# A change to a kernel

A Trainium2 kernel in raw Bass. Each change is traced through the code before it is run; then its result is given, and at the end why.

## The inputs

From the reference program:

~~~python
D_MODEL = 1024
BATCH = 1
SEQ = 1024
DEPTH = 1
N_BRANCHES = 4
BRANCH_WIDTH = D_MODEL // 4
RMS_EPS = 1e-6
CONV_WIDTH = 4
GLA_HEADS = 4
GLA_DV = BRANCH_WIDTH // GLA_HEADS
GLA_DK = GLA_DV // 2
GLA_RANK = 16
GLA_GATE_NORM = 16.0
GLA_CHUNK = 64
GLA_QK_W = GLA_HEADS * GLA_DK
GLA_V_W = GLA_HEADS * GLA_DV
LRU_WIDTH = BRANCH_WIDTH
LRU_BLOCKS = 4
LRU_C = 8.0
DIFF_HEADS = 4
DIFF_DV = BRANCH_WIDTH // DIFF_HEADS
DIFF_DH = DIFF_DV // 2
DIFF_QK_W = DIFF_HEADS * 2 * DIFF_DH
DIFF_V_W = DIFF_HEADS * DIFF_DV
Q_BLOCK = 128
GDN_HEADS = 4
GDN_DK = BRANCH_WIDTH // GDN_HEADS
GDN_DV = BRANCH_WIDTH // GDN_HEADS
GDN_CHUNK = 64
GDN_QK_W = GDN_HEADS * GDN_DK
GDN_V_W = GDN_HEADS * GDN_DV
IN_SPLITS = (GLA_QK_W, GLA_QK_W, GLA_V_W, GLA_V_W, 2 * GLA_RANK,
             LRU_WIDTH, LRU_WIDTH,
             DIFF_QK_W, DIFF_QK_W, DIFF_V_W,
             2 * GDN_QK_W + GDN_V_W, GDN_V_W, 4 * GDN_HEADS)
D_IN = sum(IN_SPLITS)
MEM_LEN = 256
XATTN_HEADS = 4
TOP_K = 2
~~~

The reference program's inputs, by name, type and shape:

~~~text
x: float32 [1, 1024, 1024]
mem: float32 [1, 256, 1024]
mix_norm: float32 [1, 1024]
w_in: float32 [1, 1024, 3120]
gla_lr_up: float32 [1, 2, 16, 128]
gla_lr_bias: float32 [1, 2, 128]
gla_norm: float32 [1, 64]
lru_conv_w: float32 [1, 4, 256]
lru_conv_b: float32 [1, 256]
lru_w_a: float32 [1, 2, 4, 64, 64]
lru_b_a: float32 [1, 2, 256]
lru_w_x: float32 [1, 2, 4, 64, 64]
lru_b_x: float32 [1, 2, 256]
lru_lambda: float32 [1, 2, 256]
diff_lq1: float32 [1, 32]
diff_lk1: float32 [1, 32]
diff_lq2: float32 [1, 32]
diff_lk2: float32 [1, 32]
diff_norm: float32 [1, 64]
gdn_conv_w: float32 [1, 4, 768]
gdn_a_log: float32 [1, 2, 4]
gdn_dt_bias: float32 [1, 2, 4]
gdn_norm: float32 [1, 64]
merge_w: float32 [1, 4, 1024, 1024]
merge_b: float32 [1, 4, 1024]
branch_up: float32 [1, 4, 256, 1024]
mix_out: float32 [1, 1024, 1024]
xattn_norm: float32 [1, 1024]
mem_norm: float32 [1, 1024]
xattn_wq: float32 [1, 1024, 1024]
xattn_wkv: float32 [1, 1024, 2048]
xattn_wo: float32 [1, 1024, 1024]
moe_norm: float32 [1, 1024]
moe_w_group: float32 [1, 1024, 4]
moe_b_group: float32 [1, 4]
moe_w_expert: float32 [1, 1024, 32]
moe_b_expert: float32 [1, 32]
moe_w1: float32 [1, 32, 1024, 512]
moe_w3: float32 [1, 32, 1024, 512]
moe_w2: float32 [1, 32, 512, 1024]
final_norm: float32 [1024]
~~~

## The kernel

This version passes the check below. Parts that the changes do not touch are left out, as marked.

~~~python
import math
from contextlib import ExitStack
import concourse.bass as bass
from concourse import mybir
P = 128
T = 1024
D = 1024
KT = D // P
TT = T // P
NH = 4
WS = 256.0
GSCALE = 1 / 16
# ... lines 13 to 49 left out
    def mark(self, *key):
        self.n += 1
        assert key not in self.found, (self.name, key)
        self.found[key] = self.n
        return self.sem, 1
    def at(self, *key):
        if self.known is None:
            return self.sem, 1
        return self.sem, self.known[self.name][key]
    def last(self):
        return self.sem, self.n
def plan_panels(A):
# ... lines 62 to 64 left out
    def add(name, parts, groups):
        nk = max(k0 + s.shape[1] for s, k0, c0 in parts)
        panels.append(dict(name=name, parts=parts, nk=nk, groups=groups))
# ... lines 68 to 70 left out
    def tm(name):
# ... lines 72 to 74 left out
    def merge(i):
        mw = kview(A["merge_w"][i])
        up = kview(A["branch_up"][i])
        for q in range(4):
            add(f"merge{i}{q}", [(mw[:, :, q * 256:q * 256 + 256], 0, 0), (up[:, :, q * 256:q * 256 + 256], KT, 0)],
                [(kind, i, 2 * q + jt, half) for jt in range(2) for half in range(2) for kind in ("gate", "up")])
# ... lines 81 to 110 left out
def plan_schedule(panels):
    order = []
    at = [0]
# ... lines 114 to 118 left out
    def dense(*names, between=()):
        parts = []
        for n in names:
            i = index[n]
            assert i == at[0], (n, panels[at[0]]["name"])
            at[0] += 1
            groups = panels[i]["groups"]
            total = sum(parts_of(k) for k in groups)
            chunks = panels[i + 1]["nk"] // 2 if i + 1 < len(panels) else 0
            made = p = 0
            for g, kind in enumerate(groups):
                for part in range(parts_of(kind)):
                    steps = []
                    while made < chunks and made * total * 3 <= p * chunks * 4:
                        steps.append(("conv", i + 1, made))
                        made += 1
                    steps.append(("mm", i, g, part))
                    p += 1
                    if part == parts_of(kind) - 1:
                        steps.append(("evac", i, g))
                    parts.append(steps)
            parts[-1].extend(("conv", i + 1, j) for j in range(made, chunks))
        for step in between:
            if step is not None:
                order.append(step)
            elif parts:
                order.extend(parts.pop(0))
        for steps in parts:
            order.extend(steps)
    def spread(steps, names):
        total = sum(parts_of(k) for n in names for k in panels[index[n]]["groups"])
        mixed, put = [], 0
        for j, step in enumerate(steps):
            mixed.append(step)
            while put < total * (j + 1) // len(steps):
                mixed.append(None)
                put += 1
        return mixed
    def norm(which, n):
        order.append(("norm_stats", which, n))
        for tt in range(n):
            order.append(("norm_tile", which, tt))
    merge = lambda i: [f"merge{i}{q}" for q in range(4)]
    norm("x", TT)
    conv_all(0)
    dense("lx", "lg")
    order.append(("lru_pre",))
    lru = [("lru_dir", d, t) for d in range(2) for t in range(2)] + [("lru_fin",)]
    lru = [x for step in lru for x in [step] + [None] * 8]
    dense("glr_nba", "gqk", "gv", between=lru)
    gla = []
    for d in range(2):
        for name in ("pre", "sp", "scan", "exp", "mul", "kt"):
            gla += [("gla_" + name, d)] + [None] * (3 if name != "kt" else 0)
        gla += [("gla_s", d, 0)]
# ... lines 174 to 195 stand in the diff
    order.append(("merged_pair",))
    dense(*[f"mix{q}" for q in range(4)])
    norm("mem", 2)
    dense(*[f"wk{q}" for q in range(4)], *[f"wv{q}" for q in range(4)])
    norm("x1", TT)
    dense(*[f"wq{q}" for q in range(4)])
    order.extend(("xattn", g) for g in range(2 * NH))
    dense(*[f"wo{q}" for q in range(4)])
    order.append(("norm_stats", "x2", TT))
    for tt in range(TT):
        order.append(("norm_tile", "x2", tt))
        if tt:
            order.append(("router", tt - 1))
    order.append(("router", TT - 1))
    return order
def build(nc, A, out, known):
# ... lines 212 to 214 left out
    gid, chunk0, nchunk = {}, {}, 0
    for i, p in enumerate(panels):
        chunk0[i] = nchunk
        nchunk += p["nk"] // 2
        for g in range(len(p["groups"])):
            gid[i, g] = len(gid)
    last_group = {i: gid[i, len(p["groups"]) - 1] for i, p in enumerate(panels)}
    kind_of = [k for p in panels for k in p["groups"]]
    with ExitStack() as ctx:
        def sem(name):
            return ctx.enter_context(nc.semaphore(name))
        def counter(name):
            if name not in counters:
                counters[name] = Counter(sem(name), name, known)
            return counters[name]
        SB = ctx.enter_context(nc.sbuf_tensor("arena", [P, 52992], F32))
        PS = ctx.enter_context(nc.psum_tensor("psum", [P, 8, 512], F32))
        def f32(off, *shape):
            n = 1
            for s in shape:
                n *= s
            v = SB[:, off:off + n]
            if len(shape) == 2:
                v = v.rearrange("p (a b) -> p a b", b=shape[1])
            if len(shape) == 3:
                v = v.rearrange("p (a b c) -> p a b c", b=shape[1], c=shape[2])
            return v
# ... lines 242 to 251 left out
        at = [0]
# ... lines 253 to 261 left out
        H = (f16(take(4096), KT, T), f16(take(4096), KT, T))
# ... lines 263 to 270 left out
        SG = [f32(SG_OFF + 512 * s, 512) for s in range(4)]
        gain_row = f32(SG_OFF, D)
        BR = take(0)
# ... lines 274 to 290 left out
        MEMT = (f16(MG_OFF, KT, 256), f16(MG_OFF + 1024, KT, 256))
        MEM = f32(MG_OFF + 2048, 2, D)
        XK = (f16(MG_OFF + 4096, KT, 256), f16(MG_OFF + 5120, KT, 256))
        XV = (f16(MG_OFF + 6144, 2, D), f16(MG_OFF + 7168, 2, D))
        H2 = H
        XQ = MP
        XO = H
        XP = [f32(YP_OFF + 1024 * s, 4, 256) for s in range(2)]
        XPT = [(f16(YP_OFF + 2048 + 1024 * s, 2, 512), f16(YP_OFF + 2560 + 1024 * s, 2, 512)) for s in range(2)]
        o = BR
        LXP = SB[:, o:o + 2056].rearrange("p (a b) -> p a b", b=1028)
        LU = f32(o + 2056, 2, T)
        LG_ = f32(o + 4104, 2, T)
        LHS = f32(o + 6152, 2, T)
        LR_, LI_, LA_, LTH, LM, LXI, LH1 = (f32(o + 8200 + 1024 * j, T) for j in range(7))
        LW = f32(MG_OFF, 8, P)
        GQK = f32(BR, 2, T)
        TA, TB, TC = (f32(BR + 2048 + 1024 * j, T) for j in range(3))
# ... lines 309 to 311 left out
        QBD = f32(BR + 8192, NH, T)
        GOGT = f32(BR + 8192, TT, 256)
        GTMP = f32(BR + 8192 + 2048, TT, 256)
        QT_ = f32(BR + 12288, T)
        KTM = f32(BR + 13312, TT, P)
        GSM = f32(BR + 14336, TT, 256)
        GLRT = f32(BR + 16384, T)
        GVT = f32(BR + 17408, TT, 256)
        LRUP = scol(256)
        g_em, g_ee, g_eem, g_mid, g_end = (scol(TT) for _ in range(5))
        DQT = f32(BR, 2, T)
        DKT = f32(BR + 2048, 2, T)
        DVT = f32(BR + 4096, TT, 256)
        DO = f32(BR + 6144, TT, 256)
        DW = f32(BR + 8192, 1920)
        DWH = f32(BR + 10112, 1920)
# ... lines 328 to 334 stand in the diff
        d_rl = [scol(2) for _ in range(2)]
        d_c = [scol(1) for _ in range(2)]
        NQ = f32(BR, 2, T)
        NK = f32(BR + 2048, 2, T)
        NKT = f32(BR + 4096, TT, 256)
        NVT = f32(BR + 6144, TT, 256)
        NO = f32(BR + 8192, TT, 256)
        NS = [f32(BR + 10240 + 256 * d, 2, P) for d in range(2)]
        NKB = [f32(BR + 10752 + 512 * d, NH, P) for d in range(2)]
        UN = BR + 11776
        NLT = [f32(UN + 3840 * d, NH, P) for d in range(2)]
        NQT = [f32(UN + 3840 * d + 512, NH, P) for d in range(2)]
        NX = [f32(UN + 3840 * d + 1024, NH, P) for d in range(2)]
        NZ_ = [f32(UN + 3840 * d + 1536, NH, P) for d in range(2)]
        NY = [f32(UN + 3840 * d + 2048, NH, P) for d in range(2)]
        NKE = [f32(UN + 3840 * d + 2560, 2, P) for d in range(2)]
        NKD = [f32(UN + 3840 * d + 2816, 2, P) for d in range(2)]
# ... lines 352 to 358 stand in the diff
        NTMP = f32(UN + 2048, TT, 256)
        assert UN + 7680 <= 52992, UN
        NBA_ = scol(128)
        n_beta = scol(64)
        n_la = scol(64)
        n_t = [scol(64) for _ in range(4)]
        n_eg = scol(192)
        n_cd = scol(32)
        n_al = scol(8)
        BETA = n_beta.rearrange("p (d c h) -> p d c h", d=2, c=TT)
        LAd = n_la.rearrange("p (d c h) -> p d c h", d=2, c=TT)
        EG = n_eg.rearrange("p (k d c h) -> p k d c h", k=3, d=2, c=TT)
        CD = n_cd.rearrange("p (d c t) -> p d c t", d=2, c=TT)
        FIN = {
            "gla": dict(o=GO, gate=GOGT, tmp=GTMP, row=R_GLAN, scale=1.0, y=1),
            "diff": dict(o=DO, gate=None, tmp=DTMP, row=R_DIFFN, scale=0.8, y=0),
            "gdn": dict(o=NO, gate=NZT, tmp=NTMP, row=R_GDNN, scale=1.0, y=1),
# ... lines 376 to 401 left out
        H3 = f32(BR, KT, T)
# ... lines 403 to 421 left out
        def bc(ap, *shape):
            return ap.broadcast_to(list(shape))
        def heads(ap):
            return bc(ap.unsqueeze(2), P, NH, 64)
        def over(ap, n=NH):
            return bc(ap.unsqueeze(1), P, n, P)
# ... lines 428 to 525 left out
        def _(pe):
            for step in schedule:
                what = step[0]
                if what == "mm":
# ... lines 530 to 535 left out
                    if part == 0 and kind[0] == "up":
                        pe.wait_ge(*counter("vec_fin").at("y", kind[1]))
# ... lines 538 to 558 left out
                elif what == "norm_tile":
# ... lines 560 to 566 left out
                    elif which == "mem":
                        pe.wait_ge(*counter("vec_fin").at("y", 3))
# ... lines 569 to 572 left out
                    for k in range(KT):
                        tr = nc.tensor.transpose(PS[:, 2 + 2 * (tt % 2) + k // 4, (k % 4) * P:(k % 4) * P + P],
                                                 XH[tt % 2][:, k * P:k * P + P], ident)
                    tr.then_inc(*q.mark(which, "tr", tt))
# ... lines 577 to 613 left out
                elif what == "gla_s":
# ... lines 615 to 617 left out
                    cs = slice(c * P, c * P + P)
# ... lines 619 to 634 left out
                elif what == "gla_o":
# ... lines 636 to 638 left out
                    cs = slice(c * P, c * P + P)
# ... lines 640 to 651 left out
                elif what == "fin_tr":
# ... lines 653 to 655 left out
                    for ft in range(2):
                        for c in range(TT):
                            tr = nc.tensor.transpose(PS[:, 2 + 2 * ft + c // 4, (c % 4) * P:(c % 4) * P + P],
                                                     FIN[br]["o"][:, c, ft * P:ft * P + P], ident)
                        tr.then_inc(*q.mark("tr", br, ft))
                elif what == "diff_qk":
# ... lines 662 to 664 left out
                    if u == 0:
                        pe.wait_ge(*counter("act_evac").at(g_of["dv", 3]))
                        pe.wait_ge(*counter("vec_fin").at("y", 0))
# ... lines 668 to 675 left out
                elif what == "diff_tr":
# ... lines 677 to 684 left out
                    for k in range(4):
                        tr = nc.tensor.transpose(PS[:, 6, k * P:k * P + P], DS[u % 2][:, 0, (4 * r + k) * P:(4 * r + k + 1) * P], ident)
                    tr.then_inc(*q.mark("tr", u, r))
# ... lines 688 to 698 left out
                elif what == "gdn_conv":
                    s = step[1]
                    q, v, a = counter("pe_gdn"), counter("vec_gdnp"), counter("act_gdnp")
                    dst = {"nq": NQ, "nk": NK, "nv": NVF}[s]
                    if s != "nv":
                        pe.wait_ge(*counter("vec_fin").at("y", 2))
                        pe.wait_ge(*a.at("sq", s))
                        if s == "nk":
                            pe.wait_ge(*a.at("ln", "nq", 3))
# ... lines 708 to 710 left out
                    if s != "nq":
                        pe.wait_ge(*(v.at("norm", "nk") if s == "nk" else a.at("silu", "nv")))
                        for j in range(4):
                            pe.wait_ge(*(a.at("ln", "nk", j) if s == "nk" else a.at("tm", "nk", j)))
                            for cc in range(2):
                                for t in range(2):
                                    c = 2 * j + cc
                                    tr = nc.tensor.transpose(PS[:, 2 + j, cc * 256 + t * P:cc * 256 + t * P + P],
                                                             dst[:, t, c * P:c * P + P], ident)
                            tr.then_inc(*q.mark("tm", s, j))
                elif what == "gdn_scal":
                    q, v, a = counter("pe_gdn"), counter("vec_gdnp"), counter("act_gdnp")
                    pe.wait_ge(*v.at("la"))
                    pe.wait_ge(*counter("vec_fin").at("y", 2))
# ... lines 725 to 729 left out
                elif what == "gdn":
                    i, part = step[1:]
                    q, v, a, po = (counter(f"{e}_gdn") for e in ("pe", "vec", "act", "pool"))
                    for d in range(2):
                        c = i if d == 0 else TT - 1 - i
                        cs = slice(c * P, c * P + P)
                        B0, B1, B2 = (PS[:, 2 + 3 * d + b, :].rearrange("p (h n) -> p h n", h=NH) for b in range(3))
                        inc = inc_b if d else inc_f
                        if part == 0:
# ... lines 739 to 750 stand in the diff
                            for h in range(NH):
                                mm = nc.tensor.matmul(B2[:, h, :], NKB[d][:, h, :], NQ[:, h // 2, cs], start=True, stop=True)
# ... lines 753 to 758 stand in the diff
                            for t in range(2):
                                mm = nc.tensor.matmul(B1[:, t, :], NWK[d][:, t, :], inc, start=True, stop=True)
                            mm.then_inc(*q.mark("gbc", i, d))
                            pe.wait_ge(*v.at("qt", i, d))
                        elif part < 8:
                            lv = part - 1
                            if part == 2:
                                pe.wait_ge(*v.at("x", i, d, 0))
                                pe.wait_ge(*po.at("z", i, d))
                            else:
                                pe.wait_ge(*v.at("z", i, d, lv - 1))
                            for h in range(NH):
                                mm = nc.tensor.matmul(B0[:, h, :], NLT[d][:, h, :], NX[d][:, h, :], start=True, stop=True)
# ... lines 772 to 779 left out
                    for d in range(2):
# ... lines 781 to 794 left out
                        elif part == 8:
# ... lines 796 to 801 left out
                            else:
                                pe.wait_ge(*counter("pool_gdnp").at("s0"))
# ... lines 804 to 823 left out
                elif what == "xattn":
# ... lines 825 to 844 left out
                    for j in range(4):
                        pe.wait_ge(*v.at("pn", g, j // 2))
                        for m in range(2):
                            tr = nc.tensor.transpose(PS[:, 4 + m, j * P:j * P + P], XP[g % 2][:, j, m * P:m * P + P], ident)
                    tr.then_inc(*q.mark("t", g))
# ... lines 850 to 881 left out
            def x_tr(e, s, n):
# ... lines 883 to 886 left out
                for k in range(KT):
                    tr = nc.tensor.transpose(PS[:, k // 4, (k % 4) * P:(k % 4) * P + P], xs[:, k, :], ident)
                    if k % 4 == 3:
                        tr.then_inc(pe_xt, 1)
# ... lines 891 to 905 left out
            def g_tr(e):
# ... lines 907 to 909 left out
                for k in range(KE):
                    tr = nc.tensor.transpose(PS[:, 4, k * P:k * P + P], gs[:, k, :], ident)
                tr.then_inc(pe_gt, 1)
# ... lines 913 to 933 left out
        def _(sp):
            for step in schedule:
# ... lines 936 to 945 left out
                elif step[0] == "norm_stats" and step[1] == "x2":
                    sp.wait_ge(*pe_mm.at(LAST_MM))
                    sp.wait_ge(*counter("pool_merge").at(g_of["up", 3, KT - 1, 1]))
# ... lines 949 to 987 left out
        def _(act):
# ... lines 989 to 993 left out
            for step in schedule:
                what = step[0]
                if what == "conv":
# ... lines 997 to 1001 left out
                    wide = max(c0 + s.shape[2] for s, _, c0 in panels[i]["parts"])
                    S.activation(W[i % 2][0][:, 2 * j:2 * j + 2, 0:wide], LAND[c % NLAND][:, :, 0:wide],
                                 ACT.Copy, scale=WS).then_inc(*act_hi.mark(c))
                elif what == "evac":
                    i, g = step[1:]
                    n = gid[i, g]
                    kind = kind_of[n]
# ... lines 1009 to 1012 left out
                    if name == "gate":
                        if n >= 4 and kind_of[n - 4][0] == "gate":
# ... lines 1015 to 1020 left out
                    elif name in ("wk", "wv", "wq"):
# ... lines 1022 to 1025 left out
                        if name == "wq":
                            dst = XQ[0][:, kind[1], kind[2] * 512:kind[2] * 512 + 512]
                            src = bank
                        else:
                            src = bank.rearrange("p (a b) -> p a b", a=2)
                            q = kind[1]
                            dst = XK[0][:, 2 * q:2 * q + 2, :] if name == "wk" else XV[0][:, :, q * 256:q * 256 + 256]
                        S.activation(dst, src, ACT.Copy, scale=1 / WS).then_inc(*e.mark(n))
                    elif name not in ("up", "mix", "wo"):
                        if name in ("gv", "gog", "dv", "nz"):
                            dst = {"gv": GVT, "gog": GOGT, "dv": DVT, "nz": NZT}[name][:, 2 * kind[1]:2 * kind[1] + 2, :]
                            src = bank.rearrange("p (a b) -> p a b", a=2)
                        elif name == "nba":
                            dst, src = NBA_, bank[:, 0:P]
# ... lines 1040 to 1046 stand in the diff
                            dst, src = base[:, kind[1], kind[2] * 512:kind[2] * 512 + 512], bank
                        if g == 0:
                            if name == "lx":
                                act.wait_ge(*counter("pe_norm").at("x", "tr", TT - 1))
                            elif name == "gqk":
                                act.wait_ge(*counter("vec_lru").at("u", 1))
# ... lines 1053 to 1064 stand in the diff
                        S.activation(dst, src, ACT.Copy, scale=1 / WS).then_inc(*e.mark(n))
                elif what == "norm_stats":
                    which, n = step[1:]
                    a = counter("act_norm")
                    if which == "x":
                        S.dma_start(gain_row, A["gains"][0].partition_broadcast(P)).then_inc(gain_in, 16)
                        for tt in range(TT):
                            S.dma_start(X[:, tt, :], A["x"][tt * P:tt * P + P, :]).then_inc(x_in[tt], 16)
                        src = X
                    elif which == "mem":
                        act.wait_ge(*counter("vec_pair").at("merged", KT - 1))
                        act.wait_ge(*counter("pool_merge").at(g_of["up", 3, KT - 1, 1]))
# ... lines 1077 to 1100 left out
                elif what == "norm_tile":
                    which, tt = step[1:]
                    dst = {"x": H, "mem": MEMT, "x1": H2, "x2": (H3,)}[which]
                    a = counter("act_norm")
                    act.wait_ge(*counter("pe_norm").at(which, "tr", tt))
                    if which == "mem" and tt == 0:
                        act.wait_ge(*counter("vec_pair").at("merged", KT - 1))
                    for b in range(2):
                        S.activation(dst[0][:, 4 * b:4 * b + 4, tt * P:tt * P + P],
# ... lines 1110 to 1171 left out
                elif what == "gla_o":
                    d, i = step[1:]
                    if d == 0:
                        act.wait_ge(*counter("pe_gla").at("o", d, i))
                        S.activation(GO[:, i, :], PS[:, 4 + i % 2, 0:256], ACT.Copy).then_inc(*counter("act_gla").mark("o", d, i))
                elif what == "fin":
# ... lines 1178 to 1186 left out
                    if br == "gla":
                        act.wait_ge(*counter("vec_gla").at("o", 1, TT - 1))
                        act.wait_ge(*counter("pe_gla").at("o", 1, TT - 1))
                    S.activation(f["tmp"], f["o"], ACT.Square).then_inc(*a.mark("sq", br))
                    if f["gate"] is not None:
                        act.wait_ge(*counter("act_evac").at(g_of[{"gla": "gog", "gdn": "nz"}[br], 3]))
# ... lines 1193 to 1197 left out
                elif what == "fin_tr":
# ... lines 1199 to 1201 left out
                    if br != "gla":
                        act.wait_ge(*pe_mm.at(g_of["up", {"diff": 1, "gdn": 0}[br], KT - 1, 1]))
                    for ft in range(2):
                        act.wait_ge(*counter("pe_fin").at("tr", br, ft))
                        S.activation(Y[slot][0][:, ft, :], PS[:, 2 + 2 * ft:4 + 2 * ft, :].rearrange("p a b -> p (a b)"),
                                     ACT.Copy).then_inc(*a.mark("yhi", br, ft))
                elif what == "diff_pre":
# ... lines 1209 to 1211 left out
                    act.wait_ge(*counter("vec_diff").at("dots"))
# ... lines 1213 to 1223 left out
                elif what == "diff_tr" and step[2] == 0:
                    u = step[1]
                    a, q = counter("act_diff"), counter("pe_diff")
                    act.wait_ge(*q.at("tr", u, 0))
# ... lines 1228 to 1238 left out
                elif what == "gdn_conv":
                    s = step[1]
                    a, v, q = counter("act_gdnp"), counter("vec_gdnp"), counter("pe_gdn")
                    dst = {"nq": NQ, "nk": NK, "nv": NVF}[s]
                    act.wait_ge(*v.at("conv", s, 1))
                    S.activation(dst, dst, ACT.Silu).then_inc(*a.mark("silu", s))
                    if s != "nv":
                        act.wait_ge(*a.last())
                        if s == "nk":
                            act.wait_ge(*v.at("norm", "nq"))
                        S.activation(NSQ, dst, ACT.Square).then_inc(*a.mark("sq", s))
# ... lines 1250 to 1256 left out
                        S.activation(NSQ, NSQ, ACT.Exp, scale=-0.5, bias=lneighth if s == "nq" else 0.0).then_inc(*a.mark("rn", s))
                    if s != "nq":
                        for j in range(4):
                            act.wait_ge(*q.at("tm", s, j))
                            S.activation((NKT if s == "nk" else NVT)[:, 2 * j:2 * j + 2, :],
                                         PS[:, 2 + j, :].rearrange("p (c n) -> p c n", c=2), ACT.Copy).then_inc(*a.mark("tm", s, j))
                elif what == "gdn_scal":
# ... lines 1264 to 1271 left out
                    act.wait_ge(*counter("pe_gdn").at("gam"))
# ... lines 1273 to 1295 left out
                elif what == "merged_pair":
                    a = counter("act_pair")
                    act.wait_ge(*counter("pe_fin").at("tr", "gdn", 1))
                    act.wait_ge(*counter("vec_fin").at("y", 3))
                    for tt in range(TT):
                        S.dma_start(X[:, tt, :], A["x"][tt * P:tt * P + P, :]).then_inc(x_again, 16)
                    act.wait_ge(*counter("pool_merge").at(g_of["up", 3, KT - 1, 1]))
# ... lines 1303 to 1383 left out
        def _(dve):
# ... lines 1385 to 1404 left out
            for step in schedule:
# ... lines 1406 to 1414 left out
                elif what == "evac":
# ... lines 1416 to 1421 left out
                    if name == "up":
                        first = kind[1] == 1
                        dst = merged[:, kind[2], kind[3] * 512:kind[3] * 512 + 512]
# ... lines 1425 to 1427 left out
                        if not first:
                            dst = SG[2 + o % 2]
                            if n >= 4 and kind_of[n - 4][0] == "up" and kind_of[n - 4][1] != 1:
                                dve.wait_ge(*counter("pool_merge").at(n - 4))
                            elif o >= 34 and n >= 4 and kind_of[n - 4][0] != "up":
                                prev = [m for m in range(n) if kind_of[m][0] == "up"][-2]
                                dve.wait_ge(*counter("pool_merge").at(prev))
                        V.scalar_tensor_tensor(dst, bank, 1 / WS, SG[o % 2], ALU.mult, ALU.mult).then_inc(*e.mark(n))
# ... lines 1436 to 1453 left out
                elif what == "norm_tile":
# ... lines 1455 to 1457 left out
                    dst = {"x": H, "mem": MEMT, "x1": H2, "x2": None}[which]
# ... lines 1459 to 1461 left out
                    if tt >= 2:
                        dve.wait_ge(*counter("pe_norm").at(which, "tr", tt - 2))
# ... lines 1464 to 1476 left out
                elif what == "lru_pre":
# ... lines 1478 to 1491 left out
                    dve.wait_ge(*counter("act_evac").at(g_of["lx", 1, 1]))
# ... lines 1493 to 1519 left out
                elif what == "lru_fin":
# ... lines 1521 to 1525 left out
                    V.tensor_tensor(Y[0][1], LHS, Y[0][0], ALU.subtract).then_inc(*counter("vec_fin").mark("y", 1))
# ... lines 1527 to 1534 left out
                elif what == "gla_scan":
# ... lines 1536 to 1541 left out
                    for c in range(TT):
                        cs = slice(c * P, c * P + P)
# ... lines 1544 to 1556 left out
                elif what == "gla_mul":
# ... lines 1558 to 1565 left out
                    for h in range(NH):
                        hp = slice(32 * h, 32 * h + 32)
# ... lines 1568 to 1570 left out
                elif what == "gla_s":
# ... lines 1572 to 1591 left out
                    V.scalar_tensor_tensor(GST[i % 2].rearrange("p (h n) -> p h n", h=NH),
                                           PS[:, 2 + i % 2, :].rearrange("p (h n) -> p h n", h=NH), 3e38,
                                           over(inc_b if d else inc_f), ALU.min, ALU.mult).then_inc(*v.mark("st", d, i))
# ... lines 1595 to 1602 left out
                elif what == "fin":
# ... lines 1604 to 1610 left out
                    V.tensor_tensor(o3, o3, bc(fin_r.unsqueeze(2), P, 32, 64), ALU.mult).then_inc(*v.mark("n", br))
# ... lines 1612 to 1616 left out
                    else:
                        V.tensor_tensor(o3, o3, bc(gain.unsqueeze(1), P, 32, 64), ALU.mult).then_inc(*v.mark("g", br))
# ... lines 1619 to 1642 left out
                elif what == "diff_qk":
                    u = step[1]
                    h, qt = divmod(u, TT)
                    v, a, q = counter("vec_diff"), counter("act_diff"), counter("pe_diff")
# ... lines 1647 to 1652 left out
                    for m in range(2):
                        dve.wait_ge(*q.at("s", u, m))
                        if u >= 2 and m == 0:
                            dve.wait_ge(*q.at("tr", u - 2, 1))
                            dve.wait_ge(*v.at("comb", u - 2))
                        V.tensor_tensor_reduce(out=DS[u % 2][:, m, :], in0=PS[:, 2 + 2 * m:4 + 2 * m, :].rearrange("p a b -> p (a b)"),
                                               in1=DWH[:, 896 - P * qt:896 - P * qt + T], scale=1.0, scalar=-3e38,
# ... lines 1660 to 1664 left out
                elif what == "diff_comb":
                    u = step[1]
                    v, a, q = counter("vec_diff"), counter("act_diff"), counter("pe_diff")
# ... lines 1668 to 1672 left out
                    V.tensor_tensor(d_c[u % 2], d_l[u % 2][:, 0:1], d_rl[u % 2][:, 1:2], ALU.mult).then_inc(*v.mark("c0", u))
# ... lines 1674 to 1678 left out
                elif what == "diff_tr" and step[2] == 1:
                    u = step[1]
                    v, q = counter("vec_diff"), counter("pe_diff")
                    dve.wait_ge(*q.at("tr", u, 1))
                    if u >= 2:
                        dve.wait_ge(*q.at("o", u - 2))
                    V.tensor_copy(DAT[u % 2][:, 4:8, :], PS[:, 6, :].rearrange("p (k n) -> p k n", k=4)).then_inc(*v.mark("at", u, 1))
                elif what == "gdn_conv":
                    s = step[1]
                    v, a = counter("vec_gdnp"), counter("act_gdnp")
                    dst = {"nq": NQ, "nk": NK, "nv": NVF}[s]
# ... lines 1690 to 1704 stand in the diff
                        V.tensor_tensor(dst, dst, NSQ, ALU.mult).then_inc(*v.mark("norm", s))
                elif what == "gdn_scal":
                    v, a = counter("vec_gdnp"), counter("act_gdnp")
                    ba = NBA_.rearrange("p (c k d h) -> p k d c h", c=TT, k=2, d=2)
                    t3 = [x.rearrange("p (d c h) -> p d c h", d=2, c=TT) for x in n_t]
                    dtb = rows[:, R_DTB:R_DTB + 8].rearrange("p (d h) -> p d h", d=2)
                    al = n_al.rearrange("p (d h) -> p d h", d=2)
                    dve.wait_ge(*counter("act_evac").at(g_of["nba", 0]))
                    for d in range(2):
                        V.tensor_tensor(t3[0][:, d], ba[:, 1, d], bc(dtb[:, d].unsqueeze(1), P, TT, NH), ALU.add).then_inc(*v.mark("a", d))
# ... lines 1715 to 1723 left out
                    for d in range(2):
                        V.scalar_tensor_tensor(LAd[:, d], t3[0][:, d], -1.0, bc(al[:, d].unsqueeze(1), P, TT, NH), ALU.mult, ALU.mult)\
                            .then_inc(*v.mark(*(("la",) if d else ("la0",))))
                    dve.wait_ge(*a.at("eg"))
                    for par in range(2):
                        hp = slice(64 * par, 64 * par + 64)
                        V.tensor_copy(n_cd[hp, :].rearrange("p (a t) -> p a t", t=2),
                                      n_eg[hp, 128:192].rearrange("p (a t u) -> p a t u", t=2, u=2)[:, :, :, par])\
                            .then_inc(*v.mark("cd", par))
                elif what == "gdn":
                    i, part = step[1:]
                    v, a, q, po = (counter(f"{e}_gdn") for e in ("vec", "act", "pe", "pool"))
                    for d in range(2):
                        c = i if d == 0 else TT - 1 - i
                        B0, B1, B2 = (PS[:, 2 + 3 * d + b, :].rearrange("p (h n) -> p h n", h=NH) for b in range(3))
                        nm = lambda lv, dd: over(nmask[:, 7 * dd + lv, :])
                        if part == 0:
# ... lines 1741 to 1743 left out
                            dve.wait_ge(*q.at("qk", i, d))
                            V.tensor_tensor(NQT[d], B2[:, :, :], NQT[d], ALU.mult).then_inc(*v.mark("qt", i, d))
                        elif part == 1:
                            dve.wait_ge(*q.at("l0", i, d))
                            V.tensor_tensor(NX[d], B0[:, :, :], nm(0, d), ALU.mult).then_inc(*v.mark("x0m", i, d))
                            dve.wait_ge(*v.last())
                            V.tensor_tensor(NX[d], NX[d], over(ident), ALU.add).then_inc(*v.mark("x", i, d, 0))
# ... lines 1751 to 1756 left out
                    for d in range(2):
                        c = i if d == 0 else TT - 1 - i
                        B0, B1, B2 = (PS[:, 2 + 3 * d + b, :].rearrange("p (h n) -> p h n", h=NH) for b in range(3))
                        if 2 <= part < 8:
                            lv = part - 1
                            dve.wait_ge(*q.at("zy", i, d, lv))
                            if lv < 6:
                                V.tensor_tensor(NX[d], B1[:, :, :], NX[d], ALU.add).then_inc(*v.mark("x", i, d, lv))
# ... lines 1765 to 1787 left out
                elif what == "xattn":
# ... lines 1789 to 1800 left out
                    for j in range(2):
# ... lines 1802 to 1804 left out
                        V.tensor_tensor(XP[g % 2][:, 2 * j:2 * j + 2, :], XP[g % 2][:, 2 * j:2 * j + 2, :],
                                        bc(x_l[g % 2][:, 2 * j:2 * j + 2].unsqueeze(2), P, 2, 256), ALU.mult).then_inc(*v.mark("pn", g, j))
# ... lines 1807 to 1853 left out
            for t in range(1, TT + 1):
                dst = r_ap[:, t, :] if t < TT else r_at
# ... lines 1856 to 1953 left out
        def _(pool):
# ... lines 1955 to 1974 left out
            G.memset(LXP[:, :, 0:2], 0.0).then_inc(*c.mark("pad0"))
            G.memset(LXP[:, :, 2 + T:4 + T], 0.0).then_inc(*c.mark("lxpad"))
# ... lines 1977 to 1993 left out
            for step in schedule:
                what = step[0]
                if what == "evac":
                    i, g = step[1:]
                    n = gid[i, g]
                    kind = kind_of[n]
                    if kind[0] == "up" and kind[1] != 1:
                        dst = merged[:, kind[2], kind[3] * 512:kind[3] * 512 + 512]
                        pool.wait_ge(*counter("vec_evac").at(n))
                        G.tensor_tensor(dst, dst, SG[2 + (gate_no[n] - 1) % 2], ALU.add).then_inc(*counter("pool_merge").mark(n))
                elif what == "lru_dir":
                    d, t = step[1:]
                    po = counter("pool_lru")
                    if d + t == 0:
                        pool.wait_ge(*c.at("zero_row"))
                        G.dma_start(YROWS[NE * P:, :].rearrange("(b p) d -> p b d", p=P),
                                    bc(ZERO_ROW.unsqueeze(1), P, NOV, D)).then_inc(spare_rows, 16)
# ... lines 2011 to 2013 left out
                elif what == "gla_pre":
                    if step[1] == 0:
                        pool.wait_ge(*counter("vec_fin").at("y", 1))
                        pool.wait_ge(*counter("act_lru").at("yhi"))
                        G.memset(QBD, 0.0).then_inc(*counter("pool_gla").mark("qbd0"))
                elif what == "diff_pre":
                    po = counter("pool_diff")
                    pool.wait_ge(*counter("pe_fin").at("tr", "gla", 1))
                    pool.wait_ge(*counter("vec_fin").at("y", 0))
                    G.iota(DWH.bitcast(I32), pattern=[[-1, 1920]], base=896, channel_multiplier=1).then_inc(*po.mark("iota"))
# ... lines 2024 to 2026 left out
                elif what == "diff_qk":
                    u = step[1]
                    h, qt = divmod(u, TT)
                    po = counter("pool_diff")
                    if u == 0:
                        pool.wait_ge(*counter("act_evac").at(g_of["dq", 1, 1]))
                    if u >= 2:
                        pool.wait_ge(*counter("pe_diff").at("s", u - 2, 1))
                    if counter("pool_merge").n:
                        pool.wait_ge(*counter("pool_merge").last())
                    for m in range(2):
                        hp = slice(64 * (h % 2) + 32 * m, 64 * (h % 2) + 32 * m + 32)
                        G.tensor_copy(DQZ[4 * (u % 2) + 2 * (h % 2) + m][hp, :], DQT[hp, h // 2, qt * P:qt * P + P])\
                            .then_inc(*po.mark(*(("q", u) if m else ("q0", u))))
# ... lines 2041 to 2054 stand in the diff
                    for d in range(2):
                        c_ = i if d == 0 else TT - 1 - i
                        cs = slice(c_ * P, c_ * P + P)
                        inc, st = (inc_b, st_b) if d else (inc_f, st_f)
                        if part == 0:
                            if i == 0 and d == 0:
# ... lines 2061 to 2082 stand in the diff
                            G.tensor_tensor(NKD[d].rearrange("p t (u n) -> p (t u) n", u=2), k4, heads(EG[:, 1, d, c_, :]), ALU.mult)\
                                .then_inc(*po.mark("kd", i, d))
                    for d in range(2):
                        c_ = i if d == 0 else TT - 1 - i
                        inc, st = (inc_b, st_b) if d else (inc_f, st_f)
                        if part == 0:
                            pool.wait_ge(*a.at("dt", i, d))
                            G.tensor_tensor(NLT[d], NY[d], over(st), ALU.mult).then_inc(*po.mark("dt0", i, d))
                            pool.wait_ge(*po.last())
                            G.tensor_tensor(NLT[d], NLT[d], bc(BETA[:, d, c_, :].unsqueeze(2), P, NH, P), ALU.mult)\
                                .then_inc(*po.mark("dt1", i, d))
                            G.tensor_tensor(NQT[d], NY[d], over(inc), ALU.mult).then_inc(*po.mark("dts", i, d))
                        elif part == 1:
                            pool.wait_ge(*v.at("lt", i, d))
                            G.tensor_tensor(NZ_[d], NLT[d], over(nmask[:, 7 * (1 - d), :]), ALU.mult).then_inc(*po.mark("z0", i, d))
                            pool.wait_ge(*po.last())
                            G.tensor_tensor(NZ_[d], NZ_[d], over(ident), ALU.add).then_inc(*po.mark("z", i, d))
                elif what == "norm_stats" and step[1] == "x2":
                    po = counter("pool_route")
                    pool.wait_ge(*counter("pool_merge").at(g_of["up", 3, KT - 1, 1]))
                    pool.wait_ge(*pe_mm.at(LAST_MM))
                    for o_, n, b_, ch in ((0, 32, 32, 0), (32, 32, 0, 0), (64, 16, 0, 0)):
                        G.iota(K_INT[:, o_:o_ + n], pattern=[[-1 if b_ else 1, n]], base=b_, channel_multiplier=ch)\
                            .then_inc(*po.mark("iota", o_))
                    G.iota(K_INT[:, 80:88], pattern=[[P, TT]], base=0, channel_multiplier=1).then_inc(*po.mark("iota_tok"))
                    G.iota(K2_INT[:, 0:NBLK + 1], pattern=[[P, NBLK + 1]], base=0, channel_multiplier=0).then_inc(*po.mark("iota_blk"))
                    G.iota(K2_INT[:, NBLK + 1:NBLK + 1 + P], pattern=[[1, P]], base=-P, channel_multiplier=0).then_inc(*po.mark("iota"))
# ... lines 2110 to 2177 left out
~~~

## The check

Each version is built for the chip and then run in the instruction-level simulator with its race detector on. The run must end, and the outputs must be finite and agree with the reference within bounds. A version can fail by a data race, a semaphore race, a deadlock, NaN or inf, wrong values, a read of memory that it has not written, or a refusal by the build. The simulator fills memory that was never written with NaN and refuses most reads of bytes that still belong to an earlier tile.

## Change 1, to the kernel above

~~~diff
--- before.py
+++ after.py
@@ -174,22 +174,24 @@
         for i in range(TT):
             gla += [None] + [("gla_s", d, i + 1)] * (i + 1 < TT) + [None, ("gla_o", d, i)]
     dense(*merge(1), between=gla)
-    dense("gog")
-    order.extend([("fin", "gla"), ("fin_tr", "gla")])
-    dense("dq", "dk", "dv")
+    dense("gog", "dq", "dk", "dv", between=[None] * 16 + [("fin", "gla")] + [None] * 12 + [("fin_tr", "gla")])
     diff = [("diff_pre",), ("diff_qk", 0), ("diff_exp", 0), ("diff_comb", 0)]
     for u in range(NH * TT):
         more = u + 1 < NH * TT
         diff += [("diff_qk", u + 1)] * more + [("diff_tr", u, 0), None] + [("diff_exp", u + 1)] * more
         diff += [("diff_tr", u, 1), None] + [("diff_comb", u + 1)] * more + [("diff_pv", u)] + [None] * (u % 2)
     dense(*merge(0), between=diff)
-    order.extend([("fin", "diff"), ("fin_tr", "diff")])
-    for s in ("nq", "nk", "nv"):
-        dense(s)
-        order.append(("gdn_conv", s))
+    dense("nq", "nk", "nv", between=[("fin", "diff")] + [None] * 10 + [("fin_tr", "diff")] + [None] * 8 + [("gdn_conv", "nq")]
+          + [None] * 16 + [("gdn_conv", "nk")])
+    order.append(("gdn_conv", "nv"))
     order.append(("gdn_scal",))
-    gdn = [("gdn", i, part) for i in range(TT) for part in range(9)]
-    dense(*merge(2), between=spread(gdn, merge(2)))
+    gdn = [("gdn_kb", 0)]
+    for i in range(TT):
+        for part in range(9):
+            gdn += [("gdn", i, part)] + [None] * (3, 1, 0, 1, 1, 0, 1, 0, 3)[part]
+            if part == 3 and i + 1 < TT:
+                gdn += [("gdn_kb", i + 1)]
+    dense(*merge(2), between=gdn)
     dense("nz")
     order.extend([("fin", "gdn"), ("fin_tr", "gdn")])
     dense(*merge(3))
@@ -328,7 +330,7 @@
         DS = [f32(BR + 12032 + 2048 * s, 2, T) for s in range(2)]
         DAT = [f32(BR + 16128 + 1024 * s, TT, P) for s in range(2)]
         DQZ = [f32(BR + 18176 + 128 * s, P) for s in range(8)]
-        DTMP = f32(BR + 12032, TT, 256)
+        DTMP = f32(BR + 16128, TT, 256)
         d_lam = scol(4)
         d_mx = [scol(2) for _ in range(2)]
         d_l = [scol(2) for _ in range(2)]
@@ -352,7 +354,8 @@
         NWK = [f32(UN + 3840 * d + 3072, 2, P) for d in range(2)]
         NQD = [f32(UN + 3840 * d + 3328, 2, P) for d in range(2)]
         NVN = [f32(UN + 3840 * d + 3584, 2, P) for d in range(2)]
-        RAW = SB[:, UN:UN + 2056].rearrange("p (a b) -> p a b", b=1028)
+        RAW = [SB[:, o:o + 2056].rearrange("p (a b) -> p a b", b=1028) for o in (UN, BR + 8184)]
+        RAW_OF = {"nq": RAW[0], "nk": RAW[1], "nv": RAW[0]}
         NVF = f32(UN + 2056, 2, T)
         NSQ = f32(UN + 4104, 2, T)
         NZT = f32(UN, TT, 256)
@@ -739,12 +742,13 @@
                             if i == 0 and d == 0:
                                 pe.wait_ge(*counter("act_gdnp").at("tm", "nv", 3))
                                 pe.wait_ge(*counter("act_gdnp").at("eg"))
-                            pe.wait_ge(*po.at("in", i, d))
+                            pe.wait_ge(*po.at("tla", i, d))
                             if i:
                                 pe.wait_ge(*v.at("state", i - 1, d))
                                 pe.wait_ge(*(a if i - 1 < 4 else v).at("o", i - 1, d))
                             nc.tensor.matmul(B0[:, :, :], st_f if d else st_b, NX[d], start=True, stop=True)\
                                 .then_inc(*q.mark("seg", i, d))
+                            pe.wait_ge(*po.at("kb", i, d, 1, 1))
                             for h in range(NH):
                                 mm = nc.tensor.matmul(B1[:, h, :], NKB[d][:, h, :], NK[:, h // 2, cs], start=True, stop=True)
                             mm.then_inc(*q.mark("kk", i, d))
@@ -753,6 +757,7 @@
                             mm.then_inc(*q.mark("qk", i, d))
                         elif part == 1:
                             pe.wait_ge(*v.at("lt", i, d))
+                            pe.wait_ge(*po.at("lab", i, d))
                             for h in range(NH):
                                 tr = nc.tensor.transpose(B0[:, h, :], NLT[d][:, h, :], ident)
                             tr.then_inc(*q.mark("l0", i, d))
@@ -1040,7 +1045,7 @@
                         elif name == "glr":
                             dst, src = GLRT[0:32, kind[2] * 512:kind[2] * 512 + 512], bank[0:32, :]
                         elif name in ("lx", "nq", "nk", "nv"):
-                            base = LXP if name == "lx" else RAW
+                            base = LXP if name == "lx" else RAW_OF[name]
                             dst, src = base[:, kind[1], 2 + kind[2] * 512:2 + kind[2] * 512 + 512], bank
                         else:
                             base = {"lg": LG_, "gqk": GQK, "dq": DQT, "dk": DKT}[name]
@@ -1053,12 +1058,14 @@
                             elif name == "gog":
                                 act.wait_ge(*counter("pe_gla").at("o", 1, TT - 1))
                             elif name in ("dq", "dk", "dv"):
-                                act.wait_ge(*counter("pe_fin").at("tr", "gla", 1))
-                                act.wait_ge(*counter("vec_fin").at("y", 0))
+                                act.wait_ge(*counter("pe_gla").at("o", 1, TT - 1))
                             elif name == "nq":
+                                act.wait_ge(*counter("pe_diff").at("tr", NH * TT - 1, 1))
+                            elif name == "nk":
+                                act.wait_ge(*counter("pe_fin").at("tr", "diff", 1))
                                 act.wait_ge(*counter("vec_fin").at("y", 2))
-                            elif name in ("nk", "nv"):
-                                act.wait_ge(*counter("vec_gdnp").at("conv", {"nk": "nq", "nv": "nk"}[name], 1))
+                            elif name == "nv":
+                                act.wait_ge(*counter("vec_gdnp").at("conv", "nq", 1))
                             elif name == "nz":
                                 act.wait_ge(*counter("pe_gdn").at("o", TT - 1, 1))
                                 act.wait_ge(*counter("vec_gdn").at("state", TT - 1, 1))
@@ -1690,15 +1697,15 @@
                     k = {"nq": 0, "nk": 2, "nv": 4}[s]
                     dve.wait_ge(*counter("act_evac").at(g_of[s, 1, 1]))
                     if s == "nq":
-                        dve.wait_ge(*counter("pool_gdnp").at("pad"))
+                        dve.wait_ge(*counter("pool_gdnp").at("pad", 1))
                     if s == "nv":
                         dve.wait_ge(*v.at("norm", "nk"))
                     for t in range(2):
                         w = cols[:, C_GCW + 4 * (k + t):C_GCW + 4 * (k + t) + 4]
-                        V.tensor_scalar(dst[:, t, :], RAW[:, t, 0:T], w[:, 0:1], None, ALU.mult).then_inc(*v.mark("c0", s, t))
+                        V.tensor_scalar(dst[:, t, :], RAW_OF[s][:, t, 0:T], w[:, 0:1], None, ALU.mult).then_inc(*v.mark("c0", s, t))
                         for j in range(1, 4):
                             dve.wait_ge(*v.last())
-                            V.scalar_tensor_tensor(dst[:, t, :], RAW[:, t, j:j + T], w[:, j:j + 1], dst[:, t, :], ALU.mult, ALU.add)\
+                            V.scalar_tensor_tensor(dst[:, t, :], RAW_OF[s][:, t, j:j + T], w[:, j:j + 1], dst[:, t, :], ALU.mult, ALU.add)\
                                 .then_inc(*v.mark(*(("conv", s, t) if j == 3 else ("cj", s, t, j))))
                     if s != "nv":
                         dve.wait_ge(*a.at("rn", s))
@@ -2041,14 +2048,35 @@
                         pool.wait_ge(*po.last())
                 elif what == "mm" and kind_of[gid[step[1], step[2]]] == ("nq", 0, 0) and step[3] == 0:
                     po = counter("pool_gdnp")
-                    pool.wait_ge(*counter("vec_fin").at("y", 2))
-                    pool.wait_ge(*counter("pe_fin").at("tr", "diff", 1))
-                    G.memset(RAW[:, :, 0:2], 0.0).then_inc(*po.mark("pad0"))
-                    G.memset(RAW[:, :, 2 + T:4 + T], 0.0).then_inc(*po.mark("pad"))
+                    pool.wait_ge(*counter("pe_diff").at("tr", NH * TT - 1, 1))
+                    pool.wait_ge(*counter("vec_diff").at("max", NH * TT - 1, 1))
+                    G.memset(RAW[0][:, :, 0:2], 0.0).then_inc(*po.mark("pad0"))
+                    G.memset(RAW[0][:, :, 2 + T:4 + T], 0.0).then_inc(*po.mark("pad"))
+                    G.memset(RAW[1][:, :, 0:2], 0.0).then_inc(*po.mark("pad0", 1))
+                    G.memset(RAW[1][:, :, 2 + T:4 + T], 0.0).then_inc(*po.mark("pad", 1))
                     for d in range(2):
                         G.memset(NS[d], 0.0).then_inc(*po.mark(*(("s0",) if d else ("s00",))))
                         G.memset(NKB[d], 0.0).then_inc(*po.mark("kb0", d))
                     pool.wait_ge(*po.last())
+                elif what == "gdn_kb":
+                    i = step[1]
+                    po, q = counter("pool_gdn"), counter("pe_gdn")
+                    for d in range(2):
+                        c_ = i if d == 0 else TT - 1 - i
+                        cs = slice(c_ * P, c_ * P + P)
+                        if i == 0:
+                            pool.wait_ge(*counter("act_gdnp").at("tm", "nv", 3))
+                        else:
+                            pool.wait_ge(*q.at("qk", i - 1, d))
+                        for t in range(2):
+                            for u in range(2):
+                                if po.n:
+                                    pool.wait_ge(*po.last())
+                                if counter("pool_merge").n:
+                                    pool.wait_ge(*counter("pool_merge").last())
+                                hp = slice(64 * u, 64 * u + 64)
+                                G.tensor_copy(NKB[d][hp, 2 * t + u, :], NK[hp, t, cs]).then_inc(*po.mark("kb", i, d, t, u))
+                                pool.wait_ge(*po.last())
                 elif what == "gdn":
                     i, part = step[1:]
                     po, v, q, a = (counter(f"{e}_gdn") for e in ("pool", "vec", "pe", "act"))
@@ -2061,22 +2089,14 @@
                                 pool.wait_ge(*counter("vec_gdnp").at("cd", 1))
                                 pool.wait_ge(*counter("act_gdnp").at("tm", "nv", 3))
                             if i:
-                                pool.wait_ge(*v.at("z", i - 1, d, 5))
+                                pool.wait_ge(*q.at("y", i - 1, d, 6))
+                            G.tensor_tensor(NX[d], over(inc), bc(LAd[:, d, c_, :].unsqueeze(2), P, NH, P), ALU.mult)\
+                                .then_inc(*po.mark("tla", i, d))
+                            if i:
                                 pool.wait_ge(*q.at("o", i - 1, d))
                                 pool.wait_ge(*v.at("state", i - 1, d))
-                            G.tensor_tensor(NX[d], over(inc), bc(LAd[:, d, c_, :].unsqueeze(2), P, NH, P), ALU.mult)\
-                                .then_inc(*po.mark("tla", i, d))
                             G.tensor_copy(NWK[d].rearrange("p t (u n) -> p (t u) n", u=2), heads(LAd[:, d, c_, :]))\
                                 .then_inc(*po.mark("lab", i, d))
-                            for t in range(2):
-                                for u in range(2):
-                                    pool.wait_ge(*po.last())
-                                    if t + u == 0 and counter("pool_merge").n:
-                                        pool.wait_ge(*counter("pool_merge").last())
-                                    hp = slice(64 * u, 64 * u + 64)
-                                    G.tensor_copy(NKB[d][hp, 2 * t + u, :], NK[hp, t, cs]).then_inc(
-                                        *po.mark(*(("in", i, d) if t + u == 2 else ("kb", i, d, t, u))))
-                                    pool.wait_ge(*po.last())
                             k4 = NKT[:, c_, :].rearrange("p (h n) -> p h n", h=NH)
                             G.tensor_tensor(NKE[d].rearrange("p t (u n) -> p (t u) n", u=2), k4, heads(EG[:, 0, d, c_, :]), ALU.mult)\
                                 .then_inc(*po.mark("ke", i, d))
~~~

### Trace

1. The hunks, in order.
 - Schedule: `gog` joins `dq, dk, dv`, with `fin`/`fin_tr` of gla placed between. `fin`/`fin_tr` of diff and the convs of nq and nk go between the nq, nk, nv parts. `gdn` gets explicit gaps and a new step `gdn_kb`.
 - `DTMP` moves from BR+12032 to BR+16128.
 - `RAW` becomes two buffers, at UN and at BR+8184; nk uses the second.
 - PE gdn part 0 waits on `tla`, then on `kb`; part 1 also waits on `lab`.
 - ACT evac selects `RAW_OF[name]`, and the first-group waits for dq/dk/dv, nq, nk and nv change.
 - DVE gdn_conv reads `RAW_OF[s]` and waits on `pad`, 1.
 - Pool pads both RAWs after `tr` 31,1 and `max` 31,1. The NKB copies leave `gdn` part 0 for `gdn_kb`.
 - Pool part 0 issues `tla` after PE `y`(i-1,d,6) instead of DVE `z`(i-1,d,5), and checks `o` and `state` only before `lab`.

2. gla: do dq/dk/dv overwrite live bytes? DQT is BR..BR+2048 (GQK), DKT is BR+2048..4096 (TA, TB) and DVT is BR+4096..6144. The evacuations now wait only for `pe_gla` `o`,1,7, the last PE use of gla data. GOGT starts at BR+8192 and GTMP at BR+10240, beyond these. The address of GO stands in lines left out (309 to 311), so its distance from DVT cannot be settled here. QBD's bytes (BR+8192..12288) are not touched by these three evacuations.

3. DTMP: BR+16128 plus 2048 words ends at BR+18176, exactly DAT[0] and DAT[1]. DAT is read by the PV matmuls. Does Square into DTMP wait for the last of them? The `fin` waits for diff are in lines left out. DO needs those matmuls finished before it is complete, so a correct wait on DO covers DAT as well. The move takes DTMP off DS, so RAW[0] at UN = BR+11776..13832 no longer meets it. NSQ at UN+4104 = BR+15880..17928 does meet DTMP, but its Square waits for `conv`(nq,1), a DVE mark issued behind the fin work on DVE in the schedule.

4. RAW[0] against the diff stage: it covers DWH's tail (BR+11776..12032) and part of DS[0] (BR+12032..14080). DWH's last reader is the DVE `max` instruction of unit 31. Pool waits for `max` 31,1 directly. ACT for nq waits for `tr` 31,1, a PE transpose of DS[1] produced from those max/exp results. DS[0] belongs to unit 30, whose transposes come earlier in PE program order, and the Trainium skill states that matmuls complete in program order. RAW[0] closes.

5. RAW[1] in words: `SB[:, o:o + 2056]` with o = BR+8184 covers BR+8184..BR+10240. Row t=0 is BR+8184..9212 and row t=1 is BR+9212..10240. The head pads `[:, :, 0:2]` are words BR+8184, 8185 and BR+9212, 9213. The tail pads `[:, :, 2+T:4+T]`, columns 1026 and 1027, are words BR+9210, 9211 and BR+10238, 10239.
 Which diff buffers lie there? DW is BR+8192..10112 and DWH is BR+10112..12032. `DO = f32(BR + 6144, TT, 256)` has 8 × 256 = 2048 words and ends at BR+8192, not at BR+8184. Its last eight words are therefore inside RAW[1]: BR+8184 is DO[:, 7, 248] and BR+8185 is DO[:, 7, 249].

6. Is DO dead when Pool writes these words? The handler is entered at the first `mm` of nq. In the new order, `between` starts with `("fin","diff")` and ten None, and `("fin_tr","diff")` follows those ten parts. The first nq mm is the first part popped, so Pool reaches its memset after the step `fin` but before the step `fin_tr` in schedule order. Only semaphores bind the engines.
 Pool's waits are `pe_diff` `tr`(31,1) and `vec_diff` `max`(31,1). Both precede `diff_pv` 31, which produces the last part of DO. The removed waits were `vec_fin` `y`,2 and `pe_fin` `tr`,diff,1, the two that said DO had been read.
 The remaining accesses to DO are ACT `S.activation(f["tmp"], f["o"], ACT.Square)`, DVE `V.tensor_tensor(o3, o3, bc(fin_r...), ALU.mult)` with the gain multiply, and PE `FIN[br]["o"][:, c, ft * P:ft * P + P]` with c = 7, ft = 1, columns 128..255 of tile 7. All include words 248 and 249.

7. Could another Pool wait order it? Pool's merge adds wait for `vec_evac` of merge(0) groups, which at most places it behind DVE work issued before those evacuations and what DVE had waited for by then. Nothing in merge(0) can wait for the fin_tr transposes: that step comes ten nq parts later. The later PE transpose reads what DVE wrote, with no reference to Pool's `pad0`,1. DVE waits for `pad`,1 only in gdn_conv, after its fin work. PE's reads of DO[:,7,248:250] and Pool's `G.memset(RAW[1][:, :, 0:2], 0.0)` are unordered on the printed lines. A Pool handler for `fin` could stand in lines left out, but even that step precedes the transposes.

8. Would the nk evacuation be guarded? It waits for `pe_fin` `tr`,diff,1 and `vec_fin` `y`,2, so RAW[1]'s data columns are safe. Only the pads carry the hazard. Later NVT (BR+6144..8192) meets RAW[1]'s first eight words too. Its `tm` writes for nv follow the nv conv, issued on DVE after nk's conv and explicitly after `norm`,nk, so nk's reads are done. NO at BR+8192 is written only in gdn.

9. NS and NKB memsets cover BR+10240..11776, inside DWH, whose last read is covered by `max` 31,1. That closes.

10. gdn_kb: trip 0 waits for `tm`,nv,3. A middle trip, i = 4, waits for `qk`(3,d), the last printed NKB reader, and runs after part 3 of i = 3. The last, i = 7, comes after part 3 of i = 6. PE waits for `kb`(i,d,1,1), the last of four copies, each followed by a Pool wait. No cycle is seen: `qk`(i-1) is issued in part 0 and the copies come later.

11. `tla` into NX now waits for PE `y`(i-1,d,6). The printed DVE NX updates end at lv 5, before PE's level-6 work. The exact place of the `y` 6 mark is in left-out lines and stays open. NWK still waits for `o` and `state` of i-1, and PE part 1 waits for `lab` before its `gbc` matmuls read NWK.

12. Weighing: the pad memset into the last eight words of DO is unordered with the transposes on every schedule, and with the final normalisation on DVE and ACT as well. If it lands early, two columns of one tile become zero and the values also go wrong, but the race detector meets the unordered pair first. The forecast is a data race in SBUF between Pool's RAW[1] head-pad memset and the fin accesses to DO.

Verdict before the run: it fails with a data race (chance of passing: 4 in 100).

### Result

The version failed with a data race.

~~~text
RaceCondition: Single-core race (core 0)
WRITE(arena) without proper synchronization with prior op READ(arena) which is Activation instruction #372, but this WRITE is only synchronized with Activation instructions through #370.
Prior Instruction I-12967 : ACT Activation wait:S[act_diff]>=130 out=[dt.float32@arena_set+49664:[[52992, 128], [1, 2048]]] in=[dt.float32@arena_set+39680:[[52992, 128], [1, 2048]], 0, 1, 0] func=ActivationFunctionType.Square  update:S[act_fin]++1
Current Instruction I-18197 :  PL Memset out=[dt.float32@arena_set+41720:[[52992, 128], [1028, 2], [1, 2]]] mode=Const constant=0  update:S[pool_gdnp]++1
~~~

## Trying a fix

Steps 5 to 7 found it: Pool's memset at 41720 (BR+8184) enters DO, 39680 to 41728, before diff's Square, ACT #372, is ordered. The pads need a wait for `pe_fin` `tr`,diff,1; shifting RAW[1] up eight words would meet NS instead.

~~~diff
--- before.py
+++ after.py
@@ -2053,4 +2053,5 @@
                     G.memset(RAW[0][:, :, 0:2], 0.0).then_inc(*po.mark("pad0"))
                     G.memset(RAW[0][:, :, 2 + T:4 + T], 0.0).then_inc(*po.mark("pad"))
+                    pool.wait_ge(*counter("pe_fin").at("tr", "diff", 1))
                     G.memset(RAW[1][:, :, 0:2], 0.0).then_inc(*po.mark("pad0", 1))
                     G.memset(RAW[1][:, :, 2 + T:4 + T], 0.0).then_inc(*po.mark("pad", 1))
~~~

The final DO transposes follow the normalisation that needs Square, so their mark should order Pool after every fin access. `fin_tr` precedes the nq convolution, whose DVE wait needs the pads, and no printed earlier step needs Pool, so no cycle appears. The main risk is a second fault hidden behind this one: the earlier `tla` write into NX rests on an unprinted `y` mark at level 6, and the PSUM use of the moved steps is only partly printed. Chance of passing: 77 in 100.

The patched version passed the check.

The run confirms that the added wait orders the pads with `fin`, with no deadlock; a chip did not run it. The patch cures the fault. That the transposes follow Square rests on left-out lines. It gives up early memsets of `NS` and `NKB`, now behind the transposes too; the wait could instead stand beside RAW[1]'s pads after that loop. The nq convolution still waits for pads it does not read. No run tested the `tla` hunk alone.

## Why change 1 failed

The message gives the rule: a write must be synchronized with a prior read of the same bytes by another engine. Before the change, Pool's pads waited for `vec_fin` `y`,2 and `pe_fin` `tr`,diff,1, and the single RAW began at `UN`, clear of DO.

A chip has the same hazard. The Trainium skill states that engines run in parallel, synchronise only through semaphores, and that unsynced access to the same memory is a real hazard. Zeroed DO columns or a spoilt pad are possible; not run.

The trace in hindsight. The forecast was right. Steps 5 and 6 decided it, and their words 248 and 249 of tile 7 are correct on a recount, as are the DTMP, DAT, NSQ and NKB ranges. Step 7 puts the PE transposes first; the message names the ACT Square, which step 6 had listed. One clause of step 2 is false: `pe_gla` `o`,1,7 is not the last PE use of gla data, because the `fin_tr` transposes of gla read GO on PE after it; this does not touch the forecast. Step 12's "two columns of one tile become zero" is one possible outcome; a later in-place DO write could also leave the pad nonzero. Steps 2, 3 and 11 rested on left-out lines, as they said. The first result settles that no unseen wait ordered the Square with the memset. The pass of the patched version shows no fault from GO's address or from `y` 6, but it does not print the lines that settle them.

To carry over. When a buffer is moved onto a free-looking region, or a write into it gets an earlier wait, compute the exact first and last word against each neighbour, and check that each write is ordered after every earlier read and write of any shared word, even for an overlap of eight words.
